# A change to a kernel

A Trainium2 kernel in raw Bass. Each change is traced through the code before it is run; then its result is given, and at the end why.

## The inputs

From the reference program:

~~~python
D_MODEL = 1024
BATCH = 1
SEQ = 1024
DEPTH = 1
DEC_BATCH = 8
DEC_SEQ = 1
PAST_LEN = 8192
PAGE_SIZE = 128
D_MIX = D_MODEL
D_CONV = D_MIX // 2
D_RET = D_MIX - D_CONV
RET_HEADS = 4
RET_HD = D_RET // RET_HEADS
CONV_WIDTH = 31
CONV_BUF = CONV_WIDTH - 1
RET_CHUNK = 128
ROPE_BASE = 10000.0
N_EXPERTS = 64
TOP_K = 6
N_GROUPS = 8
TOPK_GROUPS = 4
D_EXPERT = D_MODEL // 4
D_SHARED = D_EXPERT
ROUTED_SCALE = 2.5
MOE_BLOCK = 128
EPS = 1e-6
D_IN = 2 * D_CONV + 4 * D_RET
kernel_name = 'hybrid_conv_retention_moe_step'
F32 = jnp.float32
_drawn_inputs = setup_inputs
def setup_inputs(seed: int = 0) -> dict:
    key = jax.random.key(seed)
    ks = jax.random.split(key, 32)
    nrm = jax.random.normal
    D = D_MODEL
    return {
        'x_prompt': nrm(ks[0], (BATCH, SEQ, D), F32),
        'x_sample': nrm(ks[1], (DEC_BATCH, DEC_SEQ, D), F32),
        'c_prompt': nrm(ks[2], (BATCH, D), F32),
        'c_sample': nrm(ks[3], (DEC_BATCH, D), F32),
        'state_conv': 0.5 * nrm(ks[4], (DEPTH, DEC_BATCH, CONV_BUF, D_CONV), F32),
        'state_ret': 4.0 * nrm(ks[5], (DEPTH, DEC_BATCH, RET_HEADS, RET_HD, RET_HD), F32),
        'w_ada': 0.5 * D ** -0.5 * nrm(ks[6], (DEPTH, D, 6 * D), F32),
        'b_ada': 0.02 * nrm(ks[7], (DEPTH, 6 * D), F32),
        'g_mix': 1.0 + 0.02 * nrm(ks[8], (DEPTH, D), F32),
        'g_ffn': 1.0 + 0.02 * nrm(ks[9], (DEPTH, D), F32),
        'w_in': D ** -0.5 * nrm(ks[10], (DEPTH, D, D_IN), F32),
        'conv_w': CONV_WIDTH ** -0.5 * nrm(ks[11], (DEPTH, CONV_WIDTH, D_CONV), F32),
        'conv_b': 0.02 * nrm(ks[12], (DEPTH, D_CONV), F32),
        'conv_norm_g': 1.0 + 0.02 * nrm(ks[13], (DEPTH, D_CONV), F32),
        'conv_norm_b': 0.02 * nrm(ks[14], (DEPTH, D_CONV), F32),
        'ret_norm_g': 1.0 + 0.02 * nrm(ks[15], (DEPTH, D_RET), F32),
        'ret_norm_b': 0.02 * nrm(ks[16], (DEPTH, D_RET), F32),
        'w_out': D_MIX ** -0.5 * nrm(ks[17], (DEPTH, D_MIX, D), F32),
        'w_router': D ** -0.5 * nrm(ks[18], (DEPTH, D, N_EXPERTS), F32),
        'router_bias': 0.01 * nrm(ks[19], (DEPTH, N_EXPERTS), F32),
        'w1': D ** -0.5 * nrm(ks[20], (DEPTH, N_EXPERTS, D, D_EXPERT), F32),
        'w3': D ** -0.5 * nrm(ks[21], (DEPTH, N_EXPERTS, D, D_EXPERT), F32),
        'w2': D_EXPERT ** -0.5 * nrm(ks[22], (DEPTH, N_EXPERTS, D_EXPERT, D), F32),
        'ws1': D ** -0.5 * nrm(ks[23], (DEPTH, D, D_SHARED), F32),
        'ws3': D ** -0.5 * nrm(ks[24], (DEPTH, D, D_SHARED), F32),
        'ws2': D_SHARED ** -0.5 * nrm(ks[25], (DEPTH, D_SHARED, D), F32),
        'g_final': 1.0 + 0.02 * nrm(ks[26], (D,), F32),
    }
def setup_inputs(seed=0):
    import zlib
    import numpy as np
    out = dict(_drawn_inputs(seed))
    spreads = {}
    factors = {'g_mix': 2.864,
     'conv_norm_g': 4.073,
     'conv_norm_b': 6.124,
     'ret_norm_b': 5.031,
     'g_final': 7.669,
     'conv_b': 3.279,
     'ret_norm_g': 2.783}
    for name, (base, spread) in spreads.items():
        noise = np.random.default_rng([zlib.crc32(name.encode()), seed]).standard_normal(out[name].shape)
        drawn = base * np.exp(spread * noise) if base else spread * noise
        out[name] = __import__('jax').numpy.asarray(drawn.astype(out[name].dtype))
    for name, factor in factors.items():
        out[name] = (out[name] * factor).astype(out[name].dtype)
    return out
~~~

## The kernel

This version passes the check below. Parts that the changes do not touch are left out, as marked.

~~~python
import math
import numpy as np
import concourse.bass as bass
import concourse.mybir as mybir
from concourse.alu_op_type import AluOpType as ALU
from contextlib import ExitStack
P = 128
D = 1024
KT = D // P
SEQ, NS = 1024, 8
TP = SEQ // P
NT = TP + 1
ROWS = NT * P
DC, DR, H, HD = 512, 512, 4, 128
CT = DC // P
CW = 31
PAST = 8192
NE, NG, PER, TOPG, TOPK = 64, 8, 8, 4, 6
DE = 256
# ... lines 20 to 22 left out
TOKENS = SEQ + NS
RANKS = (10, 8, 7, 7, 6, 6, 6, 6, 6, 5, 5, 5, 5, 5, 5, 5) + (4,) * 10 + (3,) * 19 + (2,) * 12 + (1,) * 7
# ... lines 25 to 50 left out
LINE = tuple(x for group in GROUPS for x in group)
QUARTERS = ()
for group in GROUPS:
    own = [(LINE.index(x), q) for x in group for q in range(RANKS[x])]
# ... lines 55 to 74 left out
ROUNDS = -(-(TOKENS - min(CAPS)) // P)
# ... lines 76 to 82 left out
class Steps:
    def __init__(self, eng, sem):
        self.eng, self.sem, self.base, self.k = eng, sem, 0, 0
    def add(self, ins):
        ins.then_inc(self.sem, 1)
        self.k += 1
    def link(self, ins):
        self.add(ins)
        self.eng.wait_ge(self.sem, self.base + self.k)
    def at(self, base):
        self.base, self.k = base, 0
def build(nc, t, out):
    with ExitStack() as ctx:
        def sb(name, shape, dt=F32):
            return ctx.enter_context(nc.sbuf_tensor(name, shape, dt))
        def sem(name):
            return ctx.enter_context(nc.semaphore(name))
        c_in, bada_in, csilu, c_posed, cT_ready, ada_done, mod_ready, mod_stored, consts_in = (
            sem(n) for n in "c_in bada_in csilu c_posed cT_ready ada_done mod_ready mod_stored consts_in".split())
        wout_in, modv_in, smod1_in, smod2_in, smod3_in, state_zero, x_in, rope_in, xr_in, norm1_ssq, norm1_std = (
            sem(n) for n in "wout_in modv_in smod1_in smod2_in smod3_in state_zero x_in rope_in xr_in norm1_ssq norm1_std".split())
        h_scaled, h_ready, x_posed, hT_ready, ub_done, ua_done, uq_done, uk_done, uv_done, ug_done, sig_ready = (
# ... lines 105 to 112 stand in the diff
            sem(n) for n in "catB_ready wout_done y_gated x2_ready norm2_ssq norm2_std x2_stored h2_ready h2_stored h2_posed".split())
        h2T_ready, router_done, score_ready, topk_done, cvec_in, cvec_posed, cvec_ready, glu_last_out = (
            sem(n) for n in "h2T_ready router_done score_ready topk_done cvec_in cvec_posed cvec_ready glu_last_out".split())
        newconv_out, newret_out, s0_in, sconv_in, cs_posed, cs_half, s_cross_done, crossT_ready, cross_posed = (
            sem(n) for n in "newconv_out newret_out s0_in sconv_in cs_posed cs_half s_cross_done crossT_ready cross_posed".split())
        sret_ready, vmask_ready, state_mm, state_upd, disp_in, pos_done, table_filled, spare_in = (
            sem(n) for n in "sret_ready vmask_ready state_mm state_upd disp_in pos_done table_filled spare_in".split())
        dest_ready, slots_out, slot_in, slot_posed, slot_ready, rank_ready, rank_posed, line_ready, shw_in = (
            sem(n) for n in "dest_ready slots_out slot_in slot_posed slot_ready rank_ready rank_posed line_ready shw_in".split())
        xgT_ready, rounds_posed, h_done, silu_ready, hid_ready, hid_posed, hidT_ready, y_done, y_evac = (
            sem(n) for n in "xgT_ready rounds_posed h_done silu_ready hid_ready hid_posed hidT_ready y_done y_evac".split())
        x3_ready, fin_ssq, fin_std, dve_step, pool_step = (
            sem(n) for n in "x3_ready fin_ssq fin_std dve_step pool_step".split())
        pool_free, sp_free, ab_posed, ab_ready, x2_in, sample_in, x3s_ready, sample_ready = (
            sem(n) for n in "pool_free sp_free ab_posed ab_ready x2_in sample_in x3s_ready sample_ready".split())
        ada_in = [sem(f"ada_in{r}") for r in range(4)]
        win_in = [sem(f"win_in{g}") for g in range(6)]
        ring_in = [sem(f"ring_in{r}") for r in range(RING + 1)]
        acc_in = win_in[0:TP // 2]
        rows_summed = win_in[TP // 2]
        sum_done, gated = sem("sum_done"), sem("gated")
        fin_ready, fin_stored = sem("fin_ready"), sem("fin_stored")
        more_in, more_ready, rounds_known = sem("more_in"), sem("more_ready"), sem("rounds_known")
        gathered, scattered = ([sem(f"{n}{r}") for r in range(2)] for n in ("gathered", "scattered"))
# ... lines 137 to 166 left out
        ident = sb("ident", [P, P])
# ... lines 168 to 182 left out
        mods = sb("mods", [P, 5, D])
        A_m, B_m, gt_m, A_f, B_f = (mods[:, v, :] for v in range(5))
# ... lines 185 to 187 left out
        ada_part = [gret[:, s // 2, 256 * (s % 2):256 * (s % 2) + 256] for s in range(4)]
        cvec = sb("cvec", [P, 12])
        cw = sb("cw", [P, CT, CW])
        x_t = sb("x_t", [P, D])
        hT = sb("hT", [P, KT, P])
# ... lines 193 to 198 left out
        k_r = sb("k_r", [P, DR])
# ... lines 200 to 204 left out
        kT = sb("kT", [P, H, P])
# ... lines 206 to 226 left out
        ssq1, std1, rstd1, ssq2, std2, rstd2 = (st[:, i:i + 1] for i in range(6))
# ... lines 228 to 234 left out
        pick, wfull = tk[:, 384:448], tk[:, 448:512]
# ... lines 236 to 238 left out
        U = [ctx.enter_context(nc.psum_tensor(f"U{i}", [P, 512], F32)) for i in range(2)]
        X = ctx.enter_context(nc.psum_tensor("X", [P, D], F32))
        T0 = ctx.enter_context(nc.psum_tensor("T0", [P, 512], F32))
# ... lines 242 to 244 left out
        T4 = T0[:, :].rearrange("p (h n) -> p h n", h=4)
# ... lines 246 to 263 left out
        slot_i = kT[:, 0, 0:64].bitcast(I32)
        slot_w = kT[:, 1, 0:64]
        slot_base = k_d[:, 192:192 + NU]
        tok_qb = q_r[:, 0:256].bitcast(I32).rearrange("p (q b) -> p q b", q=4)
        e_row, quarter_no, steps = dcol[:, 0:1], dcol[:, 1:3], dcol[:, 3:3 + ROUNDS]
# ... lines 269 to 274 stand in the diff
        same_row = maskT[:, 0, :]
        VECTOR = (1, 0, 2, 3, 4, 5)
        ORDER = (GB, GA, GV, GQ, GG, GK)
        ADA_AT = {(0, GQ): (8,), (0, GG): (9, 10), (0, GK): (11, 12, 13, 14), (1, GB): (15, 16, 17, 18), (1, GA): (19, 20, 21, 22, 23)}
        BANK = {GB: 0, GA: 1, GV: 0, GQ: 1, GG: 0, GK: 1}
        def floor(n):
            return max(n, 0) if isinstance(n, int) else n
        def scores_of(m):
            if isinstance(m, int):
# ... lines 284 to 293 left out
        def _(sp):
            def load_ada(p):
                v, k, r = VECTOR[p // 4], p % 4, p % 4
                if p >= 4:
                    sp.wait_ge(ada_done, p - 3)
                sp.dma_start(ada_w[r], t["w_ada"][0][256 * k:256 * k + 256, D * v:D * v + D].rearrange(
                    "(k p) n -> p k n", p=P)).then_inc(ada_in[r], 16)
            def store_mod(x):
                sp.wait_ge(mod_ready, x + 1)
                for j in range(4):
                    at = D * VECTOR[x] + 256 * j
                    sp.dma_start(mod_rows[:, at:at + 256], ada_part[x % 4][32 * j:32 * j + 9, :]).then_inc(mod_stored, 16)
            sp.dma_start(xr[0:1, :], t["c_prompt"]).then_inc(c_in, 16)
            sp.dma_start(xr[1:9, :], t["c_sample"]).then_inc(c_in, 16)
            sp.dma_start(ident[:, :], t["ident"]).then_inc(c_in, 16)
            for p in range(4):
                load_ada(p)
            for j in range(4):
                cols = slice(256 * j, 256 * j + 256)
                rows = t["b_ada"].rearrange("a (v n) -> a v n", v=6)[0:1, :, cols]
                sp.dma_start(ada_bias[32 * j:32 * j + 32], rows.to_broadcast([32, 6, 256])).then_inc(bada_in, 16)
# ... lines 315 to 320 stand in the diff
                sp.dma_start(cvrow[4 * n:4 * n + 4, :], t[name][0].rearrange("(c p) -> c p", p=P)).then_inc(cvec_in, 16)
            sp.dma_start(cv[0:CW, :, :], t["conv_w"][0].rearrange("w (c p) -> w c p", p=P)).then_inc(cvec_in, 16)
            for x, g in enumerate(ORDER):
# ... lines 324 to 328 left out
                         (toks, "toks"), (dcol, "dcol"), (blk_no, "blk_no"), (quart, "quart"),
                         (shared_f, "shared_at")):
                sp.dma_start(o[:], t[n]).then_inc(consts_in, 16)
# ... lines 332 to 342 stand in the diff
            def store_route(m):
                sp.wait_ge(x2_ready, m + 1)
                sp.dma_start(x2_rows[bass.ds(m * P, P), :], xr[:, :]).then_inc(x2_stored, 16)
                sp.wait_ge(h2_ready, m + 1)
                sp.dma_start(h2_rows[bass.ds(m * P, P), :], xr[:, :]).then_inc(h2_stored, 16)
            def load_residual(j):
                if isinstance(j, int) and j == 0:
# ... lines 350 to 353 left out
                if isinstance(j, int) and j == TP:
                    sp.dma_start(xr[0:NS, :], t["x_sample"][:, 0, :]).then_inc(xr_in, 16)
                else:
                    sp.dma_start(xr[:, :], t["x_prompt"][0][bass.ds(j * P, P), :]).then_inc(xr_in, 16)
# ... lines 358 to 364 stand in the diff
            load_rope(0)
            for p in range(19, 23):
                load_ada(p)
            store_mod(3)
            load_ada(23)
# ... lines 370 to 372 left out
            for v, m in ((2, 2), (3, 4), (4, 3)):
                sp.dma_start(mods[:, v, :], everywhere(mod_rows[0:1, D * m:D * m + D])).then_inc(modv_in, 16)
            sp.dma_start(gret[:, 0, :], everywhere(t["ret_norm_g"][0:1, :])).then_inc(modv_in, 16)
# ... lines 376 to 381 stand in the diff
                for x in range(2):
                    sp.dma_start(acc_rows[bass.ds(i * 2 * P + TABLE * x - 4 * P, 2 * P), :], t["zeros"]).then_inc(spare_in, 16)
# ... lines 384 to 391 stand in the diff
            store_route(TP - 3)
            load_residual(TP - 2)
# ... lines 394 to 411 left out
            def load_down(e, r):
                sp.dma_start(ring[r][:, KT * 2 * DE:],
                             t["w2"][0][bass.ds(e, 1)].rearrange("a (p f) n -> p (a f n)", p=P)).then_inc(ring_in[r], 16)
# ... lines 415 to 418 left out
            sp.wait_ge(uk_done, NT)
# ... lines 420 to 422 left out
            sp.wait_ge(x_posed, NT)
            sp.dma_start(gt_f, everywhere(mod_rows[0:1, 5 * D:6 * D])).then_inc(x2_in, 16)
            sp.wait_ge(glu_ready, NT)
            sp.dma_start(out["new_conv_sample"][0][:, CW - 2, :], glu[0:NS, :]).then_inc(newconv_out, 16)
            sp.wait_ge(S_ready, TP)
            sp.dma_start(out["new_ret_prompt"][0, 0].rearrange("h d e -> d h e"), S[:, :, :]).then_inc(newret_out, 16)
            sp.wait_ge(y_gated, TP)
            sp.dma_start(mods[0:NS, 2, :], mod_rows[1:9, 2 * D:3 * D]).then_inc(smod2_in, 16)
            store_route(TP - 1)
            sp.dma_start(mods[0:NS, 3, :],
                         mod_rows[1:9, 4 * D:5 * D]).then_inc(smod3_in, 16)
            sp.dma_start(mods[0:NS, 4, :], mod_rows[1:9, 3 * D:4 * D]).then_inc(smod3_in, 16)
# ... lines 435 to 481 left out
            sp.dma_start(x2_s, in_pieces(x2_rows[SEQ:TOKENS, :])).then_inc(sample_in, 16)
            for b in range(NS):
                rows = slice(b * P // NS, (b + 1) * P // NS)
                sp.dma_start(gt_s[rows], in_pieces(mod_rows[1 + b:2 + b, 5 * D:6 * D])).then_inc(sample_in, 16)
# ... lines 486 to 489 left out
            sp.dma_start(acc_s, in_pieces(acc_rows[SEQ:TOKENS, :])).then_inc(sample_in, 16)
            sp.dma_start(odd_s, in_pieces(acc_rows[TABLE + SEQ:TABLE + TOKENS, :])).then_inc(sample_in, 16)
# ... lines 492 to 503 left out
        def _(pe):
            mm, tr = nc.tensor.matmul, nc.tensor.transpose
            pe.wait_ge(csilu, 1)
            for k in range(KT):
                last = tr(X[:, 16 * k:16 * k + 9], xr[0:9, P * k:P * k + P], ident[0:9, 0:9])
            last.then_inc(c_posed, 1)
            pe.wait_ge(cT_ready, 1)
            def ada_pair(p):
# ... lines 512 to 514 left out
                    pe.wait_ge(mod_ready, x - 1)
                for k in range(2):
                    for j in range(4):
# ... lines 518 to 535 stand in the diff
            tr(T0[:, P:P + 12], cvrow[0:12, :], ident[0:12, 0:12]).then_inc(cvec_posed, 1)
            def x_trans(i):
                pe.wait_ge(h_ready, i + 1)
                pe.wait_ge(h2T_ready, floor(i - 2))
                for k in range(KT):
                    last = tr(Xk[:, k, :], x_t[:, P * k:P * k + P], ident[:, :])
                last.then_inc(x_posed, 1)
            def project(i, g, done, free, n):
                pe.wait_ge(free, n)
                if isinstance(i, int) and i == 0:
                    pe.wait_ge(win_in[ORDER.index(g)], 16)
                for k in range(KT):
                    last = mm(U[BANK[g]][:, :], hT[:, k, :], w_in[:, k, 512 * g:512 * g + 512], start=k == 0, stop=k == KT - 1)
                last.then_inc(done, 1)
                if isinstance(i, int):
                    for p in ADA_AT.get((i, g), ()):
                        ada_pair(p)
            def four(src, done, free, n, ready, m, bank=T4):
                pe.wait_ge(ready, m)
                pe.wait_ge(free, n)
                for c in range(4):
                    last = tr(bank[:, c, :], src[:, P * c:P * c + P], ident[:, :])
                last.then_inc(done, 1)
# ... lines 559 to 563 left out
            def state_product(n):
                h, half = n // 2, n % 2
                pe.wait_ge(state_upd, floor(n - 1))
# ... lines 567 to 574 left out
            def router(m, n):
                pe.wait_ge(h2T_ready, m + 1)
                pe.wait_ge(S_ready, n)
# ... lines 578 to 580 left out
            def positions(m, chosen, n):
                pe.wait_ge(topk_done, m + 1)
                pe.wait_ge(catB_ready, n)
                pe.wait_ge(dest_ready, m)
                mm(pos_m, tri[:, :], chosen, start=True, stop=True)
                mm(cnt_m, mean_w[:, :], chosen, start=True, stop=True).then_inc(pos_done, 1)
            def mix_out(m):
                pe.wait_ge(catA_part, 4 * (m + 1))
                pe.wait_ge(catB_ready, m + 1)
                for n in range(2):
                    for k in range(KT):
                        last = mm(R[:, 512 * n:512 * n + 512], cat[:, k, :], w_out[:, k, 512 * n:512 * n + 512],
                                  start=k == 0, stop=k == KT - 1)
                last.then_inc(wout_done, 1)
            def body(i, front=True, tail=True, route=True, nxt=True, place=True):
                j, m = i - 1, i - 2
# ... lines 597 to 611 stand in the diff
                    pe.wait_ge(kT_ready, j + 1)
                    for h in range(H):
                        last = mm(T4[:, h, :], kT[:, h, :], qT[:, h, :], start=True, stop=True)
                    last.then_inc(scores_done, 1)
                if front:
                    project(i, GV, uv_done, sig_ready, i + 1)
                if tail and prompt:
                    pe.wait_ge(sm_ready, j + 1)
                    if isinstance(i, int) and i == 1:
# ... lines 621 to 624 left out
                    pe.wait_ge(S_ready, j)
# ... lines 626 to 631 left out
                    pe.wait_ge(kd_ready, j + 1)
# ... lines 633 to 635 left out
                    last.then_inc(ret_done, 1)
                if tail and not prompt:
                    pe.wait_ge(dest_ready, i - 3)
                    pe.wait_ge(kT_ready, j + 1)
                    pe.wait_ge(s0_in, 16 * NS)
                    pe.wait_ge(k_rot, NT)
# ... lines 642 to 651 left out
                    pe.wait_ge(kT_ready, NT)
# ... lines 653 to 665 left out
                if tail:
                    pe.wait_ge(sm_ready, min(j + 1, TP) if isinstance(j, int) else j + 1)
# ... lines 668 to 670 left out
                if tail:
                    pe.wait_ge(cen_ready, j + 1)
                    norm_sum(sq, sum2_done, sq_ready, j + 1)
                if route:
                    router(m, min(i, TP) if isinstance(i, int) else i)
                if front:
                    project(i, GK, uk_done, q_rot, i + 1)
                if tail and not prompt:
                    for n in range(H, 2 * H):
# ... lines 680 to 690 stand in the diff
            pe.wait_ge(state_zero, 1)
            body(1, route=False, place=False)
            pe.wait_ge(wout_in, 16)
# ... lines 694 to 701 stand in the diff
            mix_out(TP)
            positions(TP - 1, pick, NT)
            def tiles_of(parts):
                step = math.gcd(*(width for _, width, _ in parts))
                for at, width, weights in parts:
                    for x in range(at, at + width, step):
                        yield slice(32 * x, 32 * x + 32 * step), weights
            def up(n, parts, z):
                pe.wait_ge(xgT_ready, n + 1)
                for k in range(KT):
# ... lines 712 to 720 left out
            def down(n, parts):
                pe.wait_ge(hidT_ready, n + 1)
                pe.wait_ge(y_evac, n)
                for half in range(2):
                    for f in range(FT):
                        at = KT * 2 * DE + D * f + 512 * half
# ... lines 727 to 730 left out
            def rank_products():
# ... lines 732 to 734 left out
                mm(U[0][0:1, 64:128], blk_no[0:NE, 0:1], in_line[0:NE, :], start=True, stop=True).then_inc(rank_posed, 1)
# ... lines 736 to 749 left out
            pe.wait_ge(h2T_ready, TP)
# ... lines 751 to 777 left out
            for x in range(2, NX):
# ... lines 779 to 784 left out
                if x == 3:
                    pe.wait_ge(rounds_posed, 1)
                    mm(U[0][0:1, 0:NE], rounds_c[0:NE, :], ident[0:NE, 0:NE], start=True, stop=True).then_inc(rounds_posed, 1)
# ... lines 788 to 800 left out
            for i in range(TP):
                pe.wait_ge(acc_in[i // 2], 16 + 64)
                pe.wait_ge(gated, floor(i - 1))
# ... lines 804 to 807 left out
                if i == 1:
                    pe.wait_ge(fin_ssq, 1)
                    mm(T0[:, 0:1], same_row, ssq_f[TP], start=True, stop=True).then_inc(rows_summed, 1)
        @block.scalar
        def _(act):
# ... lines 813 to 817 left out
            nc.scalar.activation(cT[:, :, 0:9], X[:, 0:16 * KT].rearrange("p (k n) -> p k n", k=KT)[:, :, 0:9],
                                 ACT.Copy).then_inc(cT_ready, 1)
            act.wait_ge(cT_ready, 1)
            def norm1(i):
                act.wait_ge(x_in, 16 * (i + 1))
                act.wait_ge(glu_ready, i)
                nc.scalar.activation(junk, x_t[:, :], ACT.Square, accum_out=ssq1).then_inc(norm1_ssq, 1)
                act.wait_ge(norm1_ssq, i + 1)
                act.wait_ge(h_scaled, i)
                nc.scalar.activation(std1, ssq1, ACT.Sqrt, scale=1.0 / D, bias=eps_c[:, 0:1]).then_inc(norm1_std, 1)
                act.wait_ge(norm1_std, i + 1)
            def hT_copy(i):
# ... lines 830 to 835 stand in the diff
                nc.scalar.activation(junk2, xr[:, :], ACT.Square, accum_out=ssq2).then_inc(norm2_ssq, 1)
                act.wait_ge(norm2_ssq, m + 1)
                nc.scalar.activation(std2, ssq2, ACT.Sqrt, scale=1.0 / D, bias=eps_c[:, 0:1]).then_inc(norm2_std, 1)
                act.wait_ge(norm2_std, m + 1)
            def h2T_copy(m):
                act.wait_ge(h2_posed, m + 1)
                nc.scalar.activation(h2T[:, :, :], Xk, ACT.Copy).then_inc(h2T_ready, 1)
                act.wait_ge(h2T_ready, m + 1)
            def score(m):
                act.wait_ge(router_done, m + 1)
                act.wait_ge(topk_done, floor(m - 1))
                nc.scalar.activation(scores_of(m), R2[:, 0:NE], ACT.Sigmoid).then_inc(score_ready, 1)
                act.wait_ge(score_ready, m + 1)
            def body(i, front=True, tail=True, route=True, nxt=True):
                j, m = i - 1, i - 2
                if tail:
# ... lines 852 to 865 stand in the diff
                    act.wait_ge(uv_done, i + 1)
                    act.wait_ge(ret_done, i)
                    nc.scalar.activation(v_t[:, :], U[0][:, :], ACT.Copy).then_inc(v_ready, 1)
                    act.wait_ge(v_ready, i + 1)
                if nxt:
                    norm1(i + 1)
                prompt = not (isinstance(j, int) and j == TP)
                if tail and not prompt:
                    act.wait_ge(s_cross_done, 1)
                    nc.scalar.activation(crossT, U[0][:, 0:H * NS].rearrange("p (h b) -> p h b", h=H),
                                         ACT.Copy).then_inc(crossT_ready, 1)
                    act.wait_ge(crossT_ready, 1)
                    for c in range(CT):
                        act.wait_ge(cs_posed, c + 1)
                        for r in range(2):
                            nc.scalar.activation(cbuf[:, c, 4 * r:4 * r + 4, 0:CW - 1],
                              T0[:, 128 * r:128 * r + 120].rearrange("p (b w) -> p b w", b=4), ACT.Copy).then_inc(
                                  cs_half, 1)
                            act.wait_ge(cs_half, 2 * c + r + 1)
                if tail:
                    act.wait_ge(gn_var, j + 1)
                    nc.scalar.activation(gstd[:, :], mv[:, :, 1], ACT.Sqrt, bias=eps_c[:, 0:1]).then_inc(gn_std, 1)
# ... lines 888 to 890 left out
                if tail:
                    act.wait_ge(cen_ready, j + 1)
                    nc.scalar.activation(sq, cv[:, :, :], ACT.Square).then_inc(sq_ready, 1)
                    act.wait_ge(sq_ready, j + 1)
                if tail:
                    act.wait_ge(sum2_done, j + 1)
                    nc.scalar.activation(T0[:, P:2 * P], T0[:, 0:P], ACT.Sqrt, bias=eps_c[:, 0:1]).then_inc(std_c, 1)
# ... lines 898 to 900 left out
                if front:
                    act.wait_ge(ug_done, i + 1)
                    act.wait_ge(ret_ready, i)
                    nc.scalar.activation(sg[:, :], U[0][:, :], ACT.Silu).then_inc(sg_ready, 1)
                    act.wait_ge(sg_ready, i + 1)
                if tail:
                    act.wait_ge(cnorm_ready, j + 1)
                    act.wait_ge(router_done, m + 1)
                    for c in range(CT):
                        nc.scalar.activation(cat[:, c, :], cv[:, c, :], ACT.Silu, scale=cvec[:, CT + c:CT + c + 1],
                                             bias=cvec[:, 2 * CT + c:2 * CT + c + 1]).then_inc(catA_part, 1)
                        act.wait_ge(catA_part, 4 * j + c + 1)
                if tail:
# ... lines 914 to 939 stand in the diff
                act.wait_ge(h_done, n + 1)
                act.wait_ge(hid_ready, n)
                nc.scalar.activation(hsil, U[1][:, 0:DE], ACT.Silu).then_inc(silu_ready, 1)
# ... lines 943 to 958 left out
            def last_norm(i, ssq):
                nc.scalar.activation(std_f[i], ssq, ACT.Sqrt, scale=1.0 / D, bias=eps_c[:, 0:1]).then_inc(fin_std, 1)
# ... lines 961 to 970 left out
        def _(dve):
            v = nc.vector
            own = Steps(dve, dve_step)
            link = own.link
# ... lines 975 to 978 left out
            link(v.memset(cT, 0.0))
            v.memset(S[:, :, :], 0.0).then_inc(state_zero, 1)
# ... lines 981 to 991 stand in the diff
                    dve.wait_ge(mod_stored, 64 * 4)
                o = ada_part[x % 4]
# ... lines 994 to 996 left out
                    ins = v.scalar_tensor_tensor(o, o, 1.0, ada_gain[:, VECTOR[x] // 4, :], ALU.add, ALU.mult)
                ins.then_inc(mod_ready, 1)
# ... lines 999 to 1006 stand in the diff
            v.tensor_copy(cvec[:, :], T0[:, P:P + 12]).then_inc(cvec_ready, 1)
            dve.wait_ge(cvec_ready, 1)
            def rotate(o, bank, done, i):
                u = U[bank][:, :].rearrange("p (g d) -> p g d", d=HD // 2)
                uh = U[bank][:, :].rearrange("p (h z d) -> p h z d", h=H, z=2)
                th = rt2[:, :].rearrange("p (h z d) -> p h z d", h=H, z=2)
                half = [P, H, HD // 2]
                v.tensor_tensor(o[:, :].rearrange("p (g d) -> p g d", d=HD // 2), u,
                                rope[:, 0, :].unsqueeze(1).to_broadcast([P, 2 * H, HD // 2]), ALU.mult)
# ... lines 1016 to 1019 left out
            def conv(first, last):
                ins = None
                for w in range(first, last):
                    for c in range(CT):
                        if w == 0:
                            ins = v.tensor_scalar(cv[:, c, :], win[:, c, 0:P], cw[:, c, 0:1], cvec[:, c:c + 1], ALU.mult, ALU.add)
                        else:
                            dve.wait_ge(dve_step, own.base + conv_step[c])
# ... lines 1028 to 1091 left out
            def place(m, chosen, n):
# ... lines 1093 to 1107 left out
            def state_update(n):
                h, half = n // 2, n % 2
                dve.wait_ge(state_mm, n + 1)
                new = U[n % 2][:, :].rearrange("p (k c e) -> p k c e", k=2, c=2)
                for k in range(2):
                    sl = S0[:, 2 * half + k, :, h, :]
                    ins = v.scalar_tensor_tensor(sl, sl, float(GAMMA[h]), new[:, k], ALU.mult, ALU.add)
                ins.then_inc(state_upd, 1)
                dve.wait_ge(state_upd, n + 1)
            def body(i, front=True, tail=True, route=True, nxt=True, lag=True, late=True):
# ... lines 1118 to 1123 stand in the diff
                    conv(0, TAPS[0])
                if late:
                    place(m - 2, pick, i - 1)
                if route:
                    residual(m)
                if isinstance(i, int) and i == 1:
                    ada_vector(3)
                if tail and prompt:
# ... lines 1132 to 1136 left out
                if front:
# ... lines 1138 to 1141 left out
                    v.tensor_tensor(glu[:, :], U[1][:, :], sig[:, :], ALU.mult).then_inc(glu_ready, 1)
# ... lines 1143 to 1145 left out
                if tail and prompt:
                    v.tensor_tensor(k_d[:, :].rearrange("p (h d) -> p h d", h=H), k_r[:, :].rearrange("p (h d) -> p h d", h=H),
                                    bc(k_dec, h3), ALU.mult).then_inc(kd_ready, 1)
                    dve.wait_ge(kd_ready, j + 1)
                    if isinstance(i, int) and i == 1:
                        ada_vector(5)
                    dve.wait_ge(scores_done, j + 1)
                    v.tensor_tensor(sm[:, :, :], T4, maskT[:, :, :], ALU.mult).then_inc(sm_ready, 1)
                    dve.wait_ge(sm_ready, j + 1)
                    conv(TAPS[2], TAPS[3])
                    dve.wait_ge(ret_done, j + 1)
# ... lines 1157 to 1161 left out
                    ins.then_inc(S_ready, 1)
                    dve.wait_ge(S_ready, j + 1)
# ... lines 1164 to 1252 left out
            before = own.base + own.k
# ... lines 1254 to 1336 left out
            v.tensor_reduce(rounds_c[0:NE, :], over[0:NE, :], AX.X, ALU.add).then_inc(rounds_posed, 1)
# ... lines 1338 to 1378 left out
            link(v.reciprocal(rstd_f[TP], std_f[TP]))
            v.scalar_tensor_tensor(acc_s, acc_s, rstd_f[TP], g_s, ALU.mult, ALU.mult).then_inc(sample_ready, 1)
        @block.gpsimd
        def _(pool):
            g_ = nc.gpsimd
# ... lines 1384 to 1390 stand in the diff
                own.link(g_.tensor_tensor(o, o, gret[:, 0, :], ALU.mult))
                own.link(g_.tensor_tensor(o, o, gret[:, 1, :], ALU.add))
                pool.wait_ge(sg_ready, j + 1)
                g_.tensor_tensor(o, o, sg[:, :], ALU.mult).then_inc(ret_ready, 1)
            def fill_list(m, rows=P):
                pool.wait_ge(dest_ready, m + 1)
                pool.sem_inc(pool_free, 1)
                for k in range(TOPK):
# ... lines 1399 to 1421 stand in the diff
            def gather(x):
                u, n = EXEC[x]
                pool.wait_ge(xgT_ready, floor(x - 1))
                if x == 0:
                    pool.wait_ge(x_posed, NT)
                if x == 1:
                    pool.wait_ge(wout_done, NT)
                if u is None:
                    pool.wait_ge(h2_stored, 16 * (n + 1))
                    at = shared_i[:, 0:4 * NT].rearrange("p (q b) -> p q b", q=4)[:, :, n:n + 1]
                else:
                    at = tok_qb[:, :, u:u + 1]
# ... lines 1434 to 1438 left out
            def scatter(x):
                u, n = EXEC[x]
                at = shared_i[:, 4 * NT + n:4 * NT + n + 1] if u is None else slot_i[:, u:u + 1]
# ... lines 1442 to 1474 left out
            with pool.Fori(0, ROUNDS) as rd:
                with pool.If(rd < rounds):
                    with pool.Fori(0, NE) as s:
# ... lines 1478 to 1480 left out
                        for q in range(4):
                            pool.indirect_dma_start(xgs[0][:, QW * q:QW * q + QW], None, h2_quarters,
                                                    bass.IndirectOffsetOnAxis(ap=tok_cur[:, 0, q:q + 1], axis=0),
# ... lines 1484 to 1486 left out
                        pool.indirect_dma_start(acc_rows, bass.IndirectOffsetOnAxis(ap=slot_cur, axis=0), y_sbs[0], None,
                                                bounds_check=2 * TABLE - 1, oob_is_err=True,
# ... lines 1489 to 1495 stand in the diff
    pos = np.concatenate([np.arange(SEQ), np.full(NS, PAST), np.zeros(ROWS - TOKENS)]).astype(f)
    inv = (10000.0 ** (-np.arange(HD // 2) / (HD // 2))).astype(f)
    ang = pos[:, None] * inv[None, :]
    cos, sin = np.cos(ang.astype(np.float64)), np.sin(ang.astype(np.float64))
    i = np.arange(P, dtype=np.float64)
    gam = np.array(GAMMA)
    rel = i[None, :] - i[:, None]
    mask = np.where(rel[:, None, :] >= 0, gam[None, :, None] ** np.maximum(rel, 0)[:, None, :], 0.0) * HD ** -0.5
    rows = np.concatenate([gam[None, :] ** (i[:, None] + 1) * HD ** -0.5, gam[None, :] ** (P - 1 - i[:, None]),
                           np.tile(gam[None, :] * HD ** -0.5, (P, 1))], 1)
# ... lines 1506 to 1508 left out
    def every(row):
        return np.tile(np.asarray(row, dtype=np.float64)[None, :], (P, 1))
# ... lines 1511 to 1514 left out
    return {
        "ident": np.eye(P), "mean_w": np.full((P, P), 1.0 / DC), "tri": np.triu(np.ones((P, P)), 1), "maskT": mask,
        "rows_c": rows, "lt": np.tile((g[None, :] < g[:, None])[None], (P, 1, 1)),
        "same_row": np.kron(np.eye(NS), np.ones((P // NS, P // NS))),
        "rope": np.stack([cos, -sin, sin], 1), "blk_no": i[:, None], "quart": (i // 32)[:, None] / 4,
        "list_base": base, "list_pad": np.tile(np.stack([TOKENS + entry % P, 0.0 * entry], 1), (NE, 1)), "toks": token,
        "dcol": np.concatenate([LCAP // 32 * i[:, None], np.resize([q for _, q in QUARTERS], 2 * P).reshape(2, P).T,
                                np.tile(P * np.arange(ROUNDS)[None, :], (P, 1))], 1),
# ... lines 1523 to 1525 left out
        "disp": np.concatenate([every(NE - 1.0 - e), every(np.resize([LINE[x] for x, _ in QUARTERS], 2 * P)), every(LINE), every(CAPS), base], 1),
    }
OUTS = {
    "y_prompt": (1, SEQ, D), "y_sample": (NS, 1, D), "new_conv_prompt": (1, 1, CW - 1, DC), "new_ret_prompt": (1, 1, H, HD, HD),
    "new_conv_sample": (1, NS, CW - 1, DC), "new_ret_sample": (1, NS, H, HD, HD),
}
def kernel(**inputs):
    import concourse.bacc as bacc
    from concourse.bass_utils import run_bass_kernel_spmd
# ... lines 1535 to 1540 stand in the diff
    r = run_bass_kernel_spmd(nc, [{"in_" + name: a for name, a in arrays.items()}], core_ids=[0])
    return tuple(r.results[0]["out_" + name] for name in OUTS)
~~~

## The check

Each version is built for the chip and then run in the instruction-level simulator with its race detector on. The run must end, and the outputs must be finite and agree with the reference within bounds. A version can fail by a data race, a semaphore race, a deadlock, NaN or inf, wrong values, a read of memory that it has not written, or a refusal by the build. The simulator fills memory that was never written with NaN and refuses most reads of bytes that still belong to an earlier tile.

## Change 1, to the kernel above

~~~diff
--- before.py
+++ after.py
@@ -105,8 +105,8 @@
             sem(n) for n in "h_scaled h_ready x_posed hT_ready ub_done ua_done uq_done uk_done uv_done ug_done sig_ready".split())
         glu_ready, q_rot, k_rot, v_ready, sg_ready, glu_posed, win_ready, q_posed, qT_ready, k_posed, kT_ready = (
             sem(n) for n in "glu_ready q_rot k_rot v_ready sg_ready glu_posed win_ready q_posed qT_ready k_posed kT_ready".split())
-        scores_done, sm_ready, kd_ready, ret_done, S_ready, conv_ready, win_shifted, sum1_done, cen_ready = (
-            sem(n) for n in "scores_done sm_ready kd_ready ret_done S_ready conv_ready win_shifted sum1_done cen_ready".split())
+        scores_done, sm_ready, kd_ready, ret_done, S_ready, conv_ready, win_shifted, xT_in, sum1_done, cen_ready = (
+            sem(n) for n in "scores_done sm_ready kd_ready ret_done S_ready conv_ready win_shifted xT_in sum1_done cen_ready".split())
         sq_ready, sum2_done, std_c, cnorm_ready, catA_part, gn_var, gn_std, gn_ready, ret_ready, ret_posed = (
             sem(n) for n in "sq_ready sum2_done std_c cnorm_ready catA_part gn_var gn_std gn_ready ret_ready ret_posed".split())
         catB_ready, wout_done, y_gated, x2_ready, norm2_ssq, norm2_std, x2_stored, h2_ready, h2_stored, h2_posed = (
@@ -269,6 +269,7 @@
         list_q = list_tab.rearrange("(r j) a -> r (j a)", j=32)
         blk_no = sb("blk_no", [P, 1])
         pos_m, cnt_m = R2[:, 0:NE], R2[:, NE:2 * NE]
+        A_col, B_col = mods[:, 1, 0:KT], mods[:, 1, KT:2 * KT]
         gt_f, g_fin = mods[:, 0, :], mods[:, 1, :]
         x2_t += [mods[:, 2, :], mods[:, 3, :]]
         x2_s, gt_s, g_s = (gret[:, 0, SW * x:SW * x + SW] for x in range(3))
@@ -315,6 +316,7 @@
                 for x, name in enumerate(("g_mix", "g_ffn")):
                     sp.dma_start(ada_gain[32 * j:32 * j + 32, x, :], everywhere(t[name][0:1, cols], 32)).then_inc(bada_in, 16)
             sp.dma_start(x_t[:, :], t["x_prompt"][0, 0:P, :]).then_inc(x_in, 16)
+            sp.dma_start(hT[:, :, :], t["x_prompt_t"][0:P].rearrange("p (k n) -> p k n", k=KT)).then_inc(xT_in, 16)
             for p in range(4, 8):
                 load_ada(p)
             for n, name in enumerate(("conv_b", "conv_norm_g", "conv_norm_b")):
@@ -332,11 +334,14 @@
             sp.dma_start(w_rt[:, :, :], t["w_router"][0].rearrange("(k p) n -> p k n", p=P)).then_inc(consts_in, 16)
             sp.dma_start(bias_r[:, :], everywhere(t["router_bias"][0:1, :])).then_inc(consts_in, 16)
             def load_next(i):
-                sp.wait_ge(x_posed, i + 1)
+                sp.wait_ge(norm1_ssq, i + 1)
                 if isinstance(i, int) and i + 1 == TP:
                     sp.dma_start(x_t[0:NS, :], t["x_sample"][:, 0, :]).then_inc(x_in, 16)
                 else:
                     sp.dma_start(x_t[:, :], t["x_prompt"][0][bass.ds((i + 1) * P, P), :]).then_inc(x_in, 16)
+            def load_turned(i):
+                sp.wait_ge(uk_done, i + 1)
+                sp.dma_start(hT[:, :, :], t["x_prompt_t"][bass.ds((i + 1) * P, P)].rearrange("p (k n) -> p k n", k=KT)).then_inc(xT_in, 16)
             def load_rope(i):
                 sp.wait_ge(k_rot, i + 1)
                 sp.dma_start(rope[:, :, :], t["rope"][bass.ds((i + 1) * P, P)]).then_inc(rope_in, 16)
@@ -358,7 +363,10 @@
             store_mod(0)
             store_mod(1)
             load_next(0)
-            for p in range(8, 19):
+            for p in range(8, 15):
+                load_ada(p)
+            load_turned(0)
+            for p in range(15, 19):
                 load_ada(p)
             store_mod(2)
             load_next(1)
@@ -376,6 +384,7 @@
             sp.dma_start(gret[:, 1, :], everywhere(t["ret_norm_b"][0:1, :])).then_inc(modv_in, 16)
             sp.dma_start(w_out[:, :, :], t["w_out"][0].rearrange("(k p) n -> p k n", p=P)).then_inc(wout_in, 16)
             sp.dma_start(list_tab.rearrange("(b r) a -> b (r a)", b=NE), t["list_pad"].rearrange("(b r) a -> b (r a)", b=NE)).then_inc(table_filled, 16)
+            load_turned(1)
             load_residual(0)
             load_rope(1)
             with sp.Fori(2, TP - 1) as i:
@@ -384,8 +393,9 @@
                 load_next(i)
                 store_route(i - 2)
                 load_residual(i - 1)
+                load_turned(i)
                 load_rope(i)
-            sp.wait_ge(h_ready, TP)
+            sp.wait_ge(hT_ready, TP)
             sp.dma_start(mods[0:NS, 0, :], mod_rows[1:9, D:2 * D]).then_inc(smod1_in, 16)
             sp.dma_start(mods[0:NS, 1, :], mod_rows[1:9, 0:D]).then_inc(smod1_in, 16)
             load_next(TP - 1)
@@ -518,18 +528,22 @@
                         last = mm(R[32 * j:32 * j + 32, 512 * (x % 2):512 * (x % 2) + 256], cT[:, 2 * k2 + k, :],
                                   ada_w[r][:, k, 256 * j:256 * j + 256], start=k2 + k == 0, stop=k2 + k == 4)
                 last.then_inc(ada_done, 1)
-            def spread_row(x, outs):
+            def turn_vector(x):
                 pe.wait_ge(mod_ready, x + 1)
-                for j in range(4):
-                    last = mm(outs[j // 2][:, 256 * (j % 2):256 * (j % 2) + 256], ident[:, 32 * j:32 * j + 1].to_broadcast([P, P]),
-                              ada_part[x][:, :], start=True, stop=True)
+                for half in range(2):
+                    last = tr(U[x][:, P * half:P * half + P], ada_part[x][:, P * half:P * half + P], ident[:, :])
                 last.then_inc(ab_posed, 1)
+            def spread_std(i):
+                pe.wait_ge(h_scaled, i + 1)
+                pe.wait_ge(h2T_ready, floor(i - 2))
+                mm(X[:, 0:P], rstd1.to_broadcast([P, P]), ident[:, :], start=True, stop=True).then_inc(x_posed, 1)
             for p in range(6):
                 ada_pair(p)
-            spread_row(0, (X[:, 0:512], X[:, 512:1024]))
+            turn_vector(0)
+            spread_std(0)
             ada_pair(6)
             ada_pair(7)
-            spread_row(1, (U[0], U[1]))
+            turn_vector(1)
             pe.wait_ge(cvec_in, 64)
             for c in range(CT):
                 tr(T0[:, 32 * c:32 * c + CW], cv[0:CW, c, :], ident[0:CW, 0:CW])
@@ -597,15 +611,15 @@
                 prompt = not (isinstance(j, int) and j == TP)
                 if tail:
                     four(q_r, q_posed, win_ready, j + 1, q_rot, j + 1)
+                if place:
+                    positions(m - 2, pick, i - 1)
+                if tail:
+                    four(k_r, k_posed, qT_ready, j + 1, k_rot, j + 1)
+                if route:
+                    mix_out(m)
                 if front:
                     pe.wait_ge(hT_ready, i + 1)
                     project(i, GB, ub_done, sg_ready, i)
-                if place:
-                    positions(m - 2, pick, i - 1)
-                if route:
-                    mix_out(m)
-                if tail:
-                    four(k_r, k_posed, qT_ready, j + 1, k_rot, j + 1)
                 if front:
                     project(i, GA, ua_done, k_rot, i)
                 if tail and prompt:
@@ -680,11 +694,12 @@
                         state_product(n)
                 if tail:
                     four(o_t[:, :, :].rearrange("p h e -> p (h e)"), ret_posed, score_ready, j, ret_ready, j + 1, R24)
-                if nxt:
-                    x_trans(i + 1)
+                if nxt and isinstance(i, int) and i + 1 == TP:
+                    x_trans(TP)
+                elif nxt:
+                    spread_std(i + 1)
                 if front:
                     four(glu, glu_posed, cnorm_ready, i, glu_ready, i + 1)
-            x_trans(0)
             pe.wait_ge(cvec_ready, 1)
             body(0, tail=False, route=False, place=False)
             pe.wait_ge(consts_in, 16 * 13)
@@ -694,8 +709,9 @@
             body(2, place=False)
             body(3, place=False)
             body(4)
-            with pe.Fori(5, TP) as i:
+            with pe.Fori(5, TP - 1) as i:
                 body(i)
+            body(TP - 1)
             body(TP, nxt=False)
             body(TP + 1, front=False, nxt=False)
             positions(TP - 2, pick, NT)
@@ -830,6 +846,13 @@
                 act.wait_ge(x_posed, i + 1)
                 nc.scalar.activation(hT[:, :, :], Xk, ACT.Copy).then_inc(hT_ready, 1)
                 act.wait_ge(hT_ready, i + 1)
+            def hT_scale(i):
+                act.wait_ge(h_ready, i + 1)
+                act.wait_ge(ab_ready, 2)
+                for k in range(KT):
+                    last = nc.scalar.activation(hT[:, k, :], hT[:, k, :], ACT.Identity, scale=A_col[:, k:k + 1], bias=B_col[:, k:k + 1])
+                last.then_inc(hT_ready, 1)
+                act.wait_ge(hT_ready, i + 1)
             def norm2(m, n):
                 act.wait_ge(x2_ready, m + 1)
                 act.wait_ge(k_rot, n)
@@ -852,14 +875,16 @@
                     act.wait_ge(q_posed, j + 1)
                     nc.scalar.activation(qT[:, :, :], T4, ACT.Copy).then_inc(qT_ready, 1)
                     act.wait_ge(qT_ready, j + 1)
+                if tail:
+                    act.wait_ge(k_posed, j + 1)
+                    nc.scalar.activation(kT[:, :, :], T4, ACT.Copy).then_inc(kT_ready, 1)
+                    act.wait_ge(kT_ready, j + 1)
+                if front and not (isinstance(i, int) and i == TP):
+                    hT_scale(i)
                 if front:
                     act.wait_ge(ub_done, i + 1)
                     nc.scalar.activation(sig[:, :], U[0][:, :], ACT.Sigmoid).then_inc(sig_ready, 1)
                     act.wait_ge(sig_ready, i + 1)
-                if tail:
-                    act.wait_ge(k_posed, j + 1)
-                    nc.scalar.activation(kT[:, :, :], T4, ACT.Copy).then_inc(kT_ready, 1)
-                    act.wait_ge(kT_ready, j + 1)
                 if route:
                     norm2(m, min(i, NT) if isinstance(i, int) else i)
                 if front:
@@ -914,26 +939,26 @@
                     act.wait_ge(ret_posed, j + 1)
                     nc.scalar.activation(cat[:, CT:, :], R24, ACT.Copy).then_inc(catB_ready, 1)
                     act.wait_ge(catB_ready, j + 1)
-                if nxt:
-                    hT_copy(i + 1)
+                if nxt and isinstance(i, int) and i + 1 == TP:
+                    hT_copy(TP)
                 if front:
                     act.wait_ge(glu_posed, i + 1)
                     act.wait_ge(win_shifted, i)
                     nc.scalar.activation(win[:, :, CW - 1:], T4, ACT.Copy).then_inc(win_ready, 1)
                     act.wait_ge(win_ready, i + 1)
             norm1(0)
-            act.wait_ge(ab_posed, 1)
-            nc.scalar.activation(A_m, X[:, :], ACT.Copy).then_inc(ab_ready, 1)
-            act.wait_ge(ab_posed, 2)
-            for c in range(2):
-                nc.scalar.activation(B_m[:, 512 * c:512 * c + 512], U[c][:, :], ACT.Copy).then_inc(ab_ready, 1)
-            hT_copy(0)
+            for x, col in enumerate((A_col, B_col)):
+                act.wait_ge(ab_posed, x + 1)
+                nc.scalar.activation(col.rearrange("p (j z) -> p j z", z=2), U[x][:, 0:2 * P].rearrange("p (z j r) -> p j z r", z=2, j=4)[:, :, :, 0],
+                                     ACT.Copy).then_inc(ab_ready, 1)
+            act.wait_ge(ab_ready, 2)
             body(0, tail=False, route=False)
             body(1, route=False)
             body(2)
             body(3)
-            with act.Fori(4, TP) as i:
+            with act.Fori(4, TP - 1) as i:
                 body(i)
+            body(TP - 1)
             body(TP, nxt=False)
             body(TP + 1, front=False, nxt=False)
             def blk_silu(n):
@@ -981,11 +1006,19 @@
             dve.wait_ge(state_zero, 1)
             def norm1(i):
                 dve.wait_ge(norm1_std, i + 1)
-                link(v.reciprocal(rstd1, std1))
+                dve.wait_ge(x_posed, i)
                 if isinstance(i, int) and i == TP:
+                    link(v.reciprocal(rstd1[0:NS, :], std1[0:NS, :]))
                     dve.wait_ge(smod1_in, 32)
-                v.scalar_tensor_tensor(x_t[:, :], x_t[:, :], rstd1, A_m, ALU.mult, ALU.mult).then_inc(h_scaled, 1)
+                    v.scalar_tensor_tensor(x_t[0:NS, :], x_t[0:NS, :], rstd1[0:NS, :], A_m[0:NS, :], ALU.mult, ALU.mult).then_inc(h_scaled, 1)
+                else:
+                    v.reciprocal(rstd1, std1).then_inc(h_scaled, 1)
                 dve.wait_ge(h_scaled, i + 1)
+            def scale_turned(i):
+                dve.wait_ge(x_posed, i + 1)
+                dve.wait_ge(xT_in, 16 * (i + 1))
+                v.tensor_tensor(hT[:, :, :], hT[:, :, :], X[:, 0:P].unsqueeze(1).to_broadcast([P, KT, P]), ALU.mult).then_inc(h_ready, 1)
+                dve.wait_ge(h_ready, i + 1)
             def ada_vector(x):
                 dve.wait_ge(ada_done, 4 * x + 4)
                 if x > 3:
@@ -999,8 +1032,8 @@
                 dve.wait_ge(mod_ready, x + 1)
             dve.wait_ge(bada_in, 16 * 12)
             ada_vector(0)
-            dve.wait_ge(ab_ready, 1)
             norm1(0)
+            scale_turned(0)
             ada_vector(1)
             dve.wait_ge(cvec_posed, 1)
             link(v.tensor_copy(cw[:, :, :], T0[:, 0:P].rearrange("p (c w) -> p c w", c=CT)[:, :, 0:CW]))
@@ -1118,6 +1151,8 @@
                 j, m = i - 1, i - 2
                 prompt = not (isinstance(j, int) and j == TP)
                 h3, c3 = [P, H, HD], [P, CT, P]
+                if front and not (isinstance(i, int) and i in (0, TP)):
+                    scale_turned(i)
                 if tail and prompt:
                     dve.wait_ge(win_ready, j + 1)
                     dve.wait_ge(catA_part, 4 * j)
@@ -1384,7 +1419,7 @@
             own = Steps(pool, pool_step)
             def shift(i):
                 pool.wait_ge(h_scaled, i + 1)
-                g_.tensor_tensor(x_t[:, :], x_t[:, :], B_m, ALU.add).then_inc(h_ready, 1)
+                g_.tensor_tensor(x_t[0:NS, :], x_t[0:NS, :], B_m[0:NS, :], ALU.add).then_inc(h_ready, 1)
             def ret_out(j):
                 o = o_t[:, :, :].rearrange("p h e -> p (h e)")
                 pool.wait_ge(gn_ready, j + 1)
@@ -1399,23 +1434,20 @@
                     pool.indirect_dma_start(list_tab, bass.IndirectOffsetOnAxis(ap=list_row[0:rows, k:k + 1], axis=0),
                                             list_val[0:rows, k, :], None, bounds_check=NE * LCAP - 1,
                                             oob_is_err=False).then_inc(slots_out, 16)
-            pool.wait_ge(ab_ready, 3)
-            shift(0)
-            shift(1)
             pool.wait_ge(modv_in, 80)
-            ret_out(0)
-            shift(2)
-            for i in range(2, 4):
-                ret_out(i - 1)
-                shift(i + 1)
+            for j in range(3):
+                ret_out(j)
             pool.wait_ge(table_filled, 16)
             before = own.k
-            with pool.Fori(4, TP) as i:
+            with pool.Fori(4, TP - 1) as i:
                 own.at((i - 4) * POOL_LOOP + before)
                 fill_list(i - 4)
                 ret_out(i - 1)
-                shift(i + 1)
                 assert own.k == POOL_LOOP, own.k
+            own.at(before + (TP - 5) * POOL_LOOP)
+            fill_list(TP - 5)
+            ret_out(TP - 2)
+            shift(TP)
             own.at(before + (TP - 4) * POOL_LOOP)
             fill_list(TP - 4)
             ret_out(TP - 1)
@@ -1489,7 +1521,7 @@
                                                 compute_op=ALU.add).then_inc(scattered[0], 16)
 GAMMA = [1.0 - 2.0 ** (-5.0 - h) for h in range(H)]
 TAPS = (16, 19, 19, 28)
-DVE_LOOP = 155
+DVE_LOOP = 154
 POOL_LOOP = 2
 def constants():
     f = np.float32
@@ -1535,6 +1567,8 @@
     nc = bacc.Bacc("TRN2", target_bir_lowering=False, num_devices=1)
     arrays = {name: np.ascontiguousarray(a) for name, a in inputs.items()}
     arrays |= {name: np.ascontiguousarray(a.astype(np.float32)) for name, a in constants().items()}
+    turned = arrays["x_prompt"][0].reshape(TP, P, KT, P)
+    arrays["x_prompt_t"] = np.ascontiguousarray(turned.transpose(0, 3, 2, 1).reshape(SEQ, D))
     t = {name: nc.dram_tensor("in_" + name, a.shape, F32, kind="ExternalInput").ap() for name, a in arrays.items()}
     out = {name: nc.dram_tensor("out_" + name, shape, F32, kind="ExternalOutput").ap() for name, shape in OUTS.items()}
     build(nc, t, out)
~~~

### Trace

1. Hunks in order.
 - Semaphore `xT_in` is added.
 - `A_col`, `B_col` name columns 0:8 and 8:16 of `mods[:, 1]`.
 - SP preloads `hT` from `x_prompt_t`; `load_next` waits `norm1_ssq` in place of `x_posed`; `load_turned` is new, placed after `load_ada(14)`, before `load_residual(0)` and in the loop; the smod1 loads wait `hT_ready` in place of `h_ready`.
 - PE: `turn_vector` (U[0], U[1]) replaces `spread_row`; `spread_std` writes `X[:, 0:P]`; positions, k transposes and `mix_out` move ahead of GB; `x_trans` stays for TP only; the loop ends at TP-1.
 - ACT: `hT_scale`; the kT copy moves before sig; A_col/B_col copies; loop split.
 - DVE: `norm1` computes only a reciprocal for prompt tiles; `scale_turned` is new.
 - Pool: only `shift(TP)` is left; loop split.
 - DVE_LOOP becomes 154; the host builds `x_prompt_t`.

2. Layout of `x_prompt_t`. `reshape(TP, P, KT, P)` is (tile, n, k, p), and `transpose(0, 3, 2, 1)` gives (tile, p, k, n). Row 128·tile+p holds (k, n), 1024 wide, which is what the rearranged load puts in `hT[p, k, n]`. The matmul needs features on partitions, so the layout is right.

3. Columns of A and B. `ada_part[x]` row 32j holds the prompt values for features 256j..256j+255. The transpose of half z puts feature 256j+128z+p at `U[x][p, 128z+32j]`. The copy reads `"p (z j r) -> p j z r"` at r=0 and writes column 2j+z, which is feature block k. Are the other rows of `ada_part` written? `cT` is zeroed and 32 wide, `ada_bias` covers 32 rows per j, so all 128 partitions are produced and no NaN enters the identity product. x=0 is VECTOR 1, the scale with `ALU.add, ALU.mult`; x=1 is the shift.

4. Broadcast of rstd. `mm(X[:, 0:P], rstd1.to_broadcast([P, P]), ident)` gives out[m, n] = rstd1[n] in every partition. The removed `spread_row` had a zero-step stationary operand of the same form. DVE then multiplies one SBUF input by one PSUM input; the Trainium skill allows VectorE at most one tensor input from PSUM, so this is legal. ACT `Identity` with [P,1] scale and bias computes x·rstd·A + B.

5. Start-up order. ACT `norm1(0)` needs `x_in` 16. DVE runs `ada_vector(0)`, then the reciprocal, h_scaled=1. PE does pairs 0–5, `turn_vector(0)` on mod_ready 1, `spread_std(0)` on h_scaled 1, x_posed=1. DVE `scale_turned(0)` needs x_posed 1 and xT_in 16, h_ready=1, then `ada_vector(1)` after pairs 6 and 7. ACT copies U[0] and U[1], ab_ready=2, and scales tile 0. Can GB of tile 0 overwrite U[0] before ACT has read it? GB follows `pe.wait_ge(hT_ready, 1)`, and `hT_scale` follows ab_ready 2. U[1] is written by GA after that. The first `hT` load could collide with a hidden early alias of `hT`; the names left out do not show one.

6. SP progress. `load_turned(0)` needs uk_done 1. `load_ada(14)` before it needs ada_done 11, from pair 10 after GG of tile 0. GK raises uk_done before its own pairs 11–14, and those four weight loads are already issued. `load_ada(18)` then needs ada_done 15, pair 14. Pairs 15–18 follow GB of tile 1, which needs xT_in 32, issued earlier. `load_turned(1)` stands after the modv, wout and table loads that body 1 needs. In the loop i=2..6 loads tiles 3..7; altogether eight loads reach 128, the value `scale_turned(7)` waits for.

7. Cycle across engines, middle trip i=5. DVE `scale_turned(5)` waits x_posed 6, produced at the end of PE body 4 on h_scaled 6, from DVE body 4. PE body 5 does q, positions, k, `mix_out(3)`, then waits hT_ready 6. ACT does qT, kT, then `hT_scale(5)`. The PE and ACT orders match: `four(k_r)` needs qT, which precedes the wait on h_ready. `residual(3)` on DVE comes after `scale_turned(5)`, and PE needs nothing from it before hT_ready. No cycle appears.

8. Moved `mix_out`. Its former position behind hT_ready carried an order with the previous reader of R. Is that order lost? `spread_std(i)` at the end of the previous PE body waits h_scaled i+1, from the same DVE `norm1(i)` that underlay the old chain, so the order survives. `positions` keeps its waits on topk_done, catB_ready and dest_ready. `four(k_r)` keeps qT_ready before it rewrites T0.

9. Reuse of `hT`, X, rstd1, `x_t`. The DMA into `hT` waits uk_done i+1; GK is the last projection (pairs 8, 9–10, 11–14 show GQ, GG, GK), and the Trainium skill says MATMULs complete in program order. X is rewritten by `spread_std(i+1)` only after PE saw hT_ready i+1, behind DVE's read, and after `h2T_ready`. rstd1 is rewritten after `dve.wait_ge(x_posed, i)`. `x_t` is reloaded after the Square, its only prompt reader now. The eight ACT writes of `hT_scale` signal on the last only; the Trainium skill calls ScalarE's queue strict FIFO, and the semaphore is attached to the last instruction itself.

10. Sample tile. smod1 overwrites rows 0:8 of `mods[:, 0:2]` after hT_ready 8, so all A_col/B_col reads are finished. `load_next(7)` waits norm1_ssq 8. DVE and Pool use rows 0:NS only, so the unwritten rest of A_m is never read; rows 8:128 of `x_t` hold finite prompt data for the transpose. h_ready goes to 9 by Pool, ordered after DVE's eighth increment through h_scaled 9. `x_trans(TP)` raises x_posed to 9, and `hT_copy(TP)` follows it.

11. Loop counts. Pool: three trips of 2, then base `before`+6, then `before`+8: fill 0–2, 3, 4 and ret 3–5, 6, 7 all appear once. DVE loses one linked reciprocal per trip, 155 to 154; `scale_turned` does not use `link`. The DVE loop is left out, but `norm1` already tested `isinstance(i, int) and i == TP` for the smod1 wait, which fits a peeled last tile. PE and ACT peel body 7 to make TP an int. `scores_of` for an int m is partly hidden; int bodies used it before.

12. The riskiest access is the in-place `hT` shared by DMA, DVE, ACT and PE; `sp.wait_ge(uk_done, i + 1)` together with xT_in, h_ready and hT_ready closes it. No fault is found in the printed lines; a hidden alias or loop bound is what remains. The forecast is a pass.

Verdict before the run: it passes the check (chance of passing: 82 in 100).

### Result

The version passed the check. It also gave the right result on a Trainium2 chip.

## Why change 1 passed

A near version deadlocked:

~~~text
DeadlockException: Deadlock detected!
simulate(): machine quiescent with 20 timeline(s) still parked — deadlock:
  Core 0: DVE waits for PE, PE waits for DVE.
  The program has branches, so an instruction said to be still to come may never run.
  Core 0: DVE is stuck at I-6314 (EventSemaphore, just before kernel.py:1020): x_posed (Sem122) is 0 and must be >= 1. PE I-1748 (Matmult, kernel.py:555) would add 1, but comes 8 instructions after I-1738, where PE is stuck; 7 more instructions would add to it.
  Core 0: PE is stuck at I-1738 (Matmult, kernel.py:534): mod_ready (Sem106) i
~~~

From that version to this one:

~~~diff
--- before.py
+++ after.py
@@ -534,7 +534,12 @@
                     last = tr(U[x][:, P * half:P * half + P], ada_part[x][:, P * half:P * half + P], ident[:, :])
                 last.then_inc(ab_posed, 1)
+            def spread_std(i):
+                pe.wait_ge(h_scaled, i + 1)
+                pe.wait_ge(h2T_ready, floor(i - 2))
+                mm(X[:, 0:P], rstd1.to_broadcast([P, P]), ident[:, :], start=True, stop=True).then_inc(x_posed, 1)
             for p in range(6):
                 ada_pair(p)
             turn_vector(0)
+            spread_std(0)
             ada_pair(6)
             ada_pair(7)
@@ -550,8 +555,4 @@
                     last = tr(Xk[:, k, :], x_t[:, P * k:P * k + P], ident[:, :])
                 last.then_inc(x_posed, 1)
-            def spread_std(i):
-                pe.wait_ge(h_scaled, i + 1)
-                pe.wait_ge(h2T_ready, floor(i - 2))
-                mm(X[:, 0:P], rstd1.to_broadcast([P, P]), ident[:, :], start=True, stop=True).then_inc(x_posed, 1)
             def project(i, g, done, free, n):
                 pe.wait_ge(free, n)
@@ -700,5 +701,4 @@
                 if front:
                     four(glu, glu_posed, cnorm_ready, i, glu_ready, i + 1)
-            spread_std(0)
             pe.wait_ge(cvec_ready, 1)
             body(0, tail=False, route=False, place=False)
~~~

The start-up is where the near version broke. DVE runs `ada_vector(0)`, `norm1(0)`, `scale_turned(0)`, then `ada_vector(1)`, and `scale_turned(0)` begins with `dve.wait_ge(x_posed, i + 1)`, that is x_posed 1. The second mod_ready increment therefore stands behind it. On PE, `turn_vector(1)` waits for exactly that value, `pe.wait_ge(mod_ready, x + 1)` = 2. The line that keeps this right is the call `spread_std(0)` placed straight after `turn_vector(0)`: it needs only h_scaled 1, already given by `norm1(0)`, and raises x_posed before PE reaches `turn_vector(1)`.

The near version called `spread_std(0)` only after `turn_vector(1)` and the conv transposes, just before `pe.wait_ge(cvec_ready, 1)`. Its message fits: DVE is stuck with x_posed 0 needing 1, and PE I-1748, which would add it, comes 8 instructions after I-1738, where PE waits on mod_ready. The message is cut off there; the value is likely 2, from `turn_vector(1)`.

The rule comes from the code and the message: each engine meets its waits in program order, so an increment written after a wait cannot satisfy what that wait depends on. The check and a chip run both passed this version.

The trace in hindsight. Step 5 decided it. It runs DVE and PE in order and has x_posed=1 from `spread_std(0)` before `ada_vector(1)`, which is the order that the near version broke. It does not name `turn_vector(1)` or say that a later call would close a cycle, and step 12 names the in-place `hT` as the riskiest access instead.

Recounted, one detail is false, without effect on the verdict: step 6 says that body 1 needs the modv, wout and table loads, but PE waits `wout_in` only after `body(1, route=False, place=False)` and Pool waits `table_filled` only after `ret_out(2)`; of the three, body 1 needs only modv, through `ret_out(0)`. Eight turned loads do reach 128, and the Pool bases are `before`+6 and `before`+8.

Steps 5 (an early alias of `hT`), 8 (readers of R) and 11 (the DVE loop) rest partly on left-out lines. The pass settles those doubts for the checked inputs.

To carry over. When a change makes one engine wait on a new product of another engine during start-up, list both engines' waits in program order and check that the product is issued before the producer's first wait on anything the consumer does later.
